# A change to a kernel

A Trainium2 kernel in raw Bass. Each change is traced through the code before it is run; then its result is given, and at the end why.

## The inputs

From the reference program:

~~~python
D_MODEL = 1024
BATCH = 1
SEQ = 256
DEPTH = 2
DEC_BATCH = 8
DEC_SEQ = 4
PAST_LEN = 1024
PAGE_SIZE = 128
N_EVEN = (DEPTH + 1) // 2
N_ODD = DEPTH // 2
H_A = 8
D_A = 64
Q_BLOCK = 128
MIX_A = H_A * D_A
H_B = 4
DK_B = 128
DV_B = 128
CONV_W = 4
DELTA_CHUNK = 64
CONV_DIM = H_B * (2 * DK_B + DV_B)
MIX_B = H_B * DV_B
MIX_EVEN = MIX_A + MIX_B
EVEN_WIDTHS = (MIX_A, MIX_A, MIX_A, H_A, CONV_DIM, H_B, H_B, MIX_B)
EVEN_PROJ = MIX_A * 3 + H_A + CONV_DIM + 2 * H_B + MIX_B
D_C = 2 * D_MODEL
H_C = 8
GD_C = D_C // H_C
CHUNK_C = 128
N_GROUPS = 4
EXPERTS_PER_GROUP = 8
N_EXPERTS = N_GROUPS * EXPERTS_PER_GROUP
TOP_K_INNER = 2
D_EXPERT = 256
EPS = 1e-6
kernel_name = 'fox_deltanet_gmlp_hmoe_step'
~~~

The reference program's inputs, by name, type and shape:

~~~text
x_prompt: float32 [1, 256, 1024]
x_sample: float32 [8, 4, 1024]
cache_k: float32 [1, 80, 128, 8, 64]
cache_v: float32 [1, 80, 128, 8, 64]
cache_logf: float32 [1, 80, 128, 8]
state_delta: float32 [1, 8, 4, 128, 128]
state_conv: float32 [1, 8, 3, 1536]
page_table: int32 [8, 8]
norm_mix: float32 [2, 1024]
norm_ffn: float32 [2, 1024]
norm_final: float32 [1024]
w_in_even: float32 [1, 1024, 3600]
w_out_even: float32 [1, 1024, 1024]
fox_forget_bias: float32 [1, 8]
dn_conv_w: float32 [1, 4, 1536]
dn_a_log: float32 [1, 4]
dn_dt_bias: float32 [1, 4]
dn_norm_w: float32 [1, 128]
w_in_odd: float32 [1, 1024, 4096]
gm_ln_w: float32 [1, 2048]
gm_ln_b: float32 [1, 2048]
gm_spatial_w: float32 [1, 8, 128, 128]
gm_spatial_b: float32 [1, 8, 128]
w_out_odd: float32 [1, 2048, 1024]
moe_router_group: float32 [2, 1024, 4]
moe_router_expert: float32 [2, 1024, 32]
moe_w_gate: float32 [2, 32, 1024, 256]
moe_w_up: float32 [2, 32, 1024, 256]
moe_w_down: float32 [2, 32, 256, 1024]
~~~

## The kernel

This version passes the check below. Parts that the changes do not touch are left out, as marked.

~~~python
from contextlib import ExitStack
import concourse.bass as bass
from concourse import mybir
F32 = mybir.dt.float32
I32 = mybir.dt.int32
ALU = mybir.AluOpType
ACT = mybir.ActivationFunctionType
AX = mybir.AxisListType
P = 128
D = 1024
KD = D // P
TP, NB, QS = 256, 8, 4
TS = NB * QS
T = TP + TS
TOK = [(0, 128), (128, 128), (256, TS)]
EPS = 1e-6
HA, DA = 8, 64
NPAIR = HA // 2
NPAGE, PG = 8, 128
HB, DB = 4, 128
CW = 4
NCT = 12
XC = (CW - 1) + TP + NB * (CW - 1 + QS)
XS = CW - 1 + TP
BIG = 1.0e30
NG, EG = 4, 8
# ... lines 27 to 29 left out
C = 96
ROUNDS = T // C
ITERS = ROUNDS * NG
SLOTS = 8
UNIT = 2048
EVEN_UNITS, ODD_UNITS, MOE_UNITS = 18, 24, 3 * EG
# ... lines 36 to 38 left out
SEMS = """x_loaded small_loaded pagetab_loaded consts ss_done rms_done h_ready hT_ps hT_done
 fz_ps fz_copied fz_abs  fz_ln fz_sig
 proj_ps proj_done w_used kv_ps kv_copied  cs_ps cs_copied cs27 cst_ps cst_done cw_ps cw_done
  conv_raw conv_done neglogf qz_ready
 pa_s_ps pa_max pa_exp pa_p pa_pt_ps pa_pt pa_o_ps pa_o
# ... lines 44 to 52 stand in the diff
    __getattr__ = dict.__getitem__
def build(nc, t):
    ctx = ExitStack()
    with ctx:
        def sb(name, shape, dt=F32):
            return ctx.enter_context(nc.sbuf_tensor(name, shape, dt))
        s = Named({n: ctx.enter_context(nc.semaphore(n)) for n in SEMS})
        s_w = [ctx.enter_context(nc.semaphore(f"w_slot{i}")) for i in range(SLOTS)]
        s_k = [ctx.enter_context(nc.semaphore(f"k_slot{i}")) for i in range(4)]
        s_v = [ctx.enter_context(nc.semaphore(f"v_slot{i}")) for i in range(4)]
        ps = ctx.enter_context(nc.psum_tensor("ps", [P, 8, 512], F32))
        x = sb("x", [P, 3, D])
        htok = sb("htok", [P, 3, D])
# ... lines 66 to 69 left out
        ident = sb("ident", [P, P])
# ... lines 71 to 75 left out
        rev = sb("rev", [P, NE])
        nw = sb("nw", [P, 5, KD])
        sm = sb("sm", [P, 520])
# ... lines 79 to 84 stand in the diff
        bsel = msk[:, 4, 0:NB]
        def col(i, n=1):
            return sm[:, i:i + n]
# ... lines 88 to 102 left out
        cwc = col(395, 48)
# ... lines 104 to 106 left out
        def wk(off, *dims):
            n = 1
            for d in dims:
                n *= d
            a = work[:, off:off + n]
            if len(dims) == 2:
                return a.rearrange("p (a b) -> p a b", a=dims[0])
            if len(dims) == 3:
                return a.rearrange("p (a b c) -> p a b c", a=dims[0], b=dims[1])
            return a
        qkT = wk(0, 8, T)
        xc = wk(2304, NCT, XC)
        cv = wk(6084, NCT, T)
        gT = wk(9540, HB, T)
        A = 10692
        qz = wk(A, NB * NPAIR, P)
        kring = wk(A + 4096, 4, 512)
        kpT = wk(A + 6144, 2, NPAIR, P)
        vring = wk(A + 7168, 4, 512)
        sS = wk(A + 9216, 1056)
# ... lines 127 to 135 stand in the diff
        ktok = htok[:, :, 0:512]
        vtok = htok[:, :, 512:1024]
        mixT = hT
        S0 = wk(0, NB * HB, P)
# ... lines 140 to 150 left out
        kdt = htok[:, :, 0:512].rearrange("p t (h e) -> p t h e", h=HB)
        vdt = htok[:, :, 512:1024].rearrange("p t (h e) -> p t h e", h=HB)
        kbe, vb, wkT, wv = dU, dMT, dT, dLT
# ... lines 154 to 160 stand in the diff
        uT = wk(6144, NU, T)
        lnw = wk(10752, DC)
# ... lines 163 to 170 left out
        M = 18496
# ... lines 172 to 177 left out
        av = wk(M + 2880, 2, FT, C)
        ysb = wk(M + 3264, D)
        rt = wk(M + 4288, 3, 212)
# ... lines 181 to 186 stand in the diff
        g8 = rt[:, :, 204:212]
        def bc(ap, shape):
            return ap.to_broadcast(shape)
        w_in = t["w_in_even"][0].rearrange("(p k) c -> p k c", k=KD)
        w_oe = t["w_out_even"][0].rearrange("(c p) d -> p c d", p=P)
# ... lines 192 to 198 stand in the diff
        def kview(u):
            return ring[:, u % SLOTS, :].rearrange("p (k c) -> p k c", k=KD)
        def cview(u):
            return ring[:, u % SLOTS, :].rearrange("p (c d) -> p c d", c=2)
        MOE0 = [EVEN_UNITS, EVEN_UNITS + ITERS * MOE_UNITS + ODD_UNITS]
# ... lines 204 to 209 stand in the diff
            for i, (r0, n) in enumerate(TOK):
                src = t["x_prompt"][0, r0:r0 + n, :] if i < 2 else t["x_sample"].rearrange("b q d -> (b q) d")
                sp.dma_start(x[0:n, i, :], src).then_inc(s.x_loaded, 16)
            def load(u, src, it=0):
                sp.dma_start(ring[:, u % SLOTS, :].rearrange("p (a b) -> p a b", a=src.shape[1]) if len(src.shape) == 3
                             else ring[:, u % SLOTS, :], src).then_inc(s_w[u % SLOTS], 16)
            def even_used(u):
                if u < 14:
                    sp.wait_ge(s.proj_ps, 2 * (u + 1))
                else:
                    sp.wait_ge(s.w_used, u - 13)
            def odd_used(j):
                if j < 8:
                    sp.wait_ge(s.gm_v_ps, 3 * (j + 1))
                elif j < 16:
                    sp.wait_ge(s.gm_u_ps, 2 * (j - 7))
                else:
                    sp.wait_ge(s.w_used, 4 + j - 15)
            def moe_used(layer, it, j):
                n = (it + layer * ITERS) * EG + j // 3 + 1
                sp.wait_ge((s.g_used, s.gu_ps, s.dn_used)[j % 3], n)
            def moe_load(layer, group, it, j):
                e = group * EG + j // 3
                w = (WG, WU, WD)[j % 3][layer, bass.ds(e, 1)]
                load(MOE0[layer] + j, w.rearrange("e (p k) f -> p (e k f)", p=P))
            for u in range(EVEN_UNITS):
# ... lines 236 to 241 stand in the diff
                        even_used(EVEN_UNITS - SLOTS + j)
# ... lines 243 to 250 stand in the diff
                            moe_used(layer, it, j - SLOTS)
                            if j < MOE_UNITS:
# ... lines 253 to 258 stand in the diff
                        if j < MOE_UNITS:
# ... lines 260 to 265 stand in the diff
                            moe_used(0, ITERS - 1, MOE_UNITS - SLOTS + j)
                        else:
                            odd_used(j - SLOTS)
                        load(ODD0 + j, odd_src[j])
            sp.wait_ge(s.fin_y, 3)
            sp.dma_start(t["y_prompt"][0, 0:P, :], htok[:, 0, :]).then_inc(s.out_misc, 16)
            sp.dma_start(t["y_prompt"][0, P:TP, :], htok[:, 1, :]).then_inc(s.out_misc, 16)
            sp.dma_start(t["y_sample"].rearrange("b q d -> (b q) d"), htok[0:TS, 2, :]).then_inc(s.out_misc, 16)
            sp.wait_ge(s.out_misc, 16 * 17)
        @block.gpsimd
        def _(pool):
            n = [0]
            def ch(ins):
                n[0] += 1
                ins.then_inc(s.pool_chain, 1)
                pool.wait_ge(s.pool_chain, n[0])
# ... lines 282 to 312 left out
            sel(bsel, [[QS, NB]], QS - 1, -1)
            ch(nc.gpsimd.iota(iota[:, 0, :], pattern=[[1, C]], base=0, channel_multiplier=0,
                              allow_small_or_imprecise_dtypes=True))
# ... lines 316 to 343 stand in the diff
            tr = nc.tensor.transpose
            def transpose_h(n):
# ... lines 346 to 368 left out
            for i, (r0, m) in enumerate(TOK):
                for k in range(KD):
# ... lines 371 to 376 stand in the diff
                if c >= 4:
                    pe.wait_ge(s.proj_done, c - 3)
# ... lines 379 to 382 left out
                last.then_inc(s.proj_ps, 1)
            pe.wait_ge(s.proj_done, 28)
            for j in range(6):
                i, (r0, m) = j // 2, TOK[j // 2]
                if j >= 3:
                    pe.wait_ge(s.kv_copied, j - 2)
                for c in range(4):
# ... lines 390 to 409 stand in the diff
                if h >= 2:
                    pe.wait_ge(s.pa_exp, 2 * (h - 1))
# ... lines 412 to 421 left out
                              skip_group_check=True)
                last.then_inc(s.pa_s_ps, 1)
# ... lines 424 to 429 stand in the diff
                    last = tr(ps[:, 2 + h % 2, P * j:P * (j + 1)], pP[:, h % 2, P * j:P * (j + 1)], ident[:, :])
                last.then_inc(s.pa_pt_ps, 1)
                pe.wait_ge(s.pa_pt, h + 1)
                if h >= 2:
                    pe.wait_ge(s.pa_o, h - 1)
# ... lines 435 to 444 left out
            pe.wait_ge(s.pa_o, HA)
            pe.wait_ge(s.qz_ready, 1)
            def k_transpose(n):
                pe.wait_ge(s_k[n % 4], 16 * (n // 4 + 1))
                if n >= 2:
                    pe.wait_ge(s.kt_done, n - 1)
                for c in range(NPAIR):
# ... lines 452 to 458 stand in the diff
                for pg in range(NPAGE):
                    lhs = lfx[:, pg, :]
# ... lines 461 to 469 left out
                for n in range(32 * grp, 32 * grp + 32):
                    if n < 32 * grp + 31:
                        k_transpose(n + 1)
                    b, pg = n // NPAGE, n % NPAGE
# ... lines 474 to 495 left out
                for n in range(32):
                    bl, pg = n // NPAGE, n % NPAGE
# ... lines 498 to 628 left out
            pe.wait_ge(s.dl_mixed, HB)
            pe.wait_ge(s.dl_su, 8)
            pe.wait_ge(s.dl_o, HB)
            out_proj(14, 4, 0)
            def moe(layer, n):
# ... lines 634 to 638 left out
                last.then_inc(s.rl_ps, 1)
                pe.wait_ge(s.rt_oh, layer + 1)
                for i, (r0, m) in enumerate(TOK):
                    for j in range(i + 1):
# ... lines 643 to 651 stand in the diff
                        for i, (r0, m) in enumerate(TOK):
                            last = mm(ps[:, k // 4, C * (k % 4):C * (k % 4 + 1)], htok[0:m, i, k::KD], pm[0:m, i, :],
                                      start=i == 0, stop=i == 2)
                    last.then_inc(s.hg_ps, 1)
# ... lines 656 to 659 left out
                    last.then_inc(s.gs_ps, 1)
                    for i, (r0, m) in enumerate(TOK):
                        last = tr(ps[0:C, 4, r0:r0 + m], pm[0:m, i, :], ident[0:m, 0:m])
                    last.then_inc(s.pt_ps, 1)
                    pe.wait_ge(s.hg_done, 2 * it + 2)
# ... lines 665 to 676 left out
                    for e in range(EG):
# ... lines 678 to 680 left out
                        for a in range(2):
# ... lines 682 to 688 left out
                            last.then_inc((s.g_used, s.gu_ps)[a], 1)
# ... lines 690 to 692 left out
                    pe.wait_ge(s.ysb_done, 2 * it + 2)
                    pe.wait_ge(s.gs_done, 2 * it + 2)
                    for j in range(6):
                        i, (r0, m) = j // 2, TOK[j // 2]
                        if j >= 4:
# ... lines 698 to 703 stand in the diff
            for j in range(8):
                wait_unit(pe, ODD0 + j)
# ... lines 706 to 752 left out
        def _(act):
            n = [0]
            A_ = nc.scalar.activation
            def ch(ins):
                n[0] += 1
                ins.then_inc(s.act_chain, 1)
                act.wait_ge(s.act_chain, n[0])
# ... lines 760 to 776 left out
            for dst, src in sl:
                act.dma_start(dst, src).then_inc(s.small_loaded, 16)
            def norm_stats(n_):
                for i, (r0, m) in enumerate(TOK):
                    A_(htok[0:m, i, :], x[0:m, i, :], ACT.Square,
                       accum_out=ss[0:m, 3 * n_ + i:3 * n_ + i + 1]).then_inc(s.ss_done, 1)
                act.wait_ge(s.ss_done, 3 * (n_ + 1))
                A_(rms[:, 3 * n_:3 * n_ + 3], ss[:, 3 * n_:3 * n_ + 3], ACT.Sqrt, scale=1.0 / D,
                   bias=epsb).then_inc(s.rms_done, 1)
# ... lines 786 to 820 stand in the diff
                    if i < 2:
                        dst = t[nm + "_prompt"][0, 0, r0:r0 + m].rearrange("l h d -> l (h d)")
# ... lines 823 to 836 stand in the diff
                    act.wait_ge(s.pa_pt_ps, h - 1)
                for qb, c0, nk in ((0, 0, P), (1, P, TP)):
                    j = 2 * h + qb
                    act.wait_ge(s.pa_max, 2 * h + 2)
                    A_(pP[:, h % 2, c0:c0 + nk], b[:, c0:c0 + nk], ACT.Exp, bias=pmax[:, j:j + 1],
# ... lines 842 to 847 stand in the diff
                    if m >= 2:
                        act.wait_ge(s.kpage_free, 4 + m - 1)
                    A_(kpT[:, m % 2], ps[:, 3 + m % 2, :].rearrange("p (c k) -> p c k", c=NPAIR),
                       ACT.Copy).then_inc(s.kt_done, 1)
                act.wait_ge(s.sa_max, grp + 1)
                A_(sS[:, 0:1056], ps[:, 0:3, :].rearrange("p a b -> p (a b)")[:, 0:1056], ACT.Exp, bias=pmax[:, 16 + grp:17 + grp],
                   accum_out=psm[:, 16 + grp:17 + grp]).then_inc(s.sa_exp, 1)
                act.wait_ge(s.sa_pt_ps, grp + 1)
                ch(A_(sPT[:, 0:8, :], ps[:, 5:7, :].rearrange("p a (b c) -> p (a b) c", c=P), ACT.Copy))
                A_(sPT[0:TS, 8, :], ps[0:TS, 7, 0:P], ACT.Copy).then_inc(s.sa_pt, 1)
            act.wait_ge(s.sa_o, 4)
# ... lines 859 to 863 left out
            for i in range(3):
                m = TOK[i][1]
                act.wait_ge(s.dl_R_ps, i + 1)
                src = ps[:, 3 + i, :].rearrange("p (h c) -> p h c", h=HB)[:, :, 0:m]
# ... lines 868 to 875 left out
            for h in range(HB):
                act.wait_ge(s.dl_o_ps, h + 1)
                A_(oT[:, h, :], ps[:, 6 + h % 2, 0:T], ACT.Copy).then_inc(s.dl_o, 1)
            act.wait_ge(s.dl_o, HB)
            A_(osq[:, :, :], oT[:, :, :], ACT.Square).then_inc(s.dl_osq, 1)
            for h in range(HB):
                act.wait_ge(s.dl_oss_ps, h + 1)
                A_(osq[:, h, :], ps[:, 2 + h, 0:T], ACT.Sqrt, scale=1.0 / DB, bias=epsb).then_inc(s.dl_orms, 1)
            act.wait_ge(s.dl_st_out, 1)
            act.dma_start(t["delta_prompt"][0, 0].rearrange("h k v -> k h v"), Sp[:, 1]).then_inc(s.out_misc, 16)
            act.wait_ge(s.dl_su, 8)
            act.dma_start(t["delta_sample"][0].rearrange("b h k v -> k (b h) v"), S0[:, :, :]).then_inc(s.out_misc, 16)
            def moe(layer, n_):
                act.wait_ge(s.x_new, 2 * layer + 1)
                norm_stats(n_)
                act.wait_ge(s.rt_e4x, 2 * layer + 1)
# ... lines 892 to 898 stand in the diff
                        A_(gs[:, 4 * e:4 * e + 4, :], ps[:, 6 + e, 0:4 * C].rearrange("p (e c) -> p e c", e=4),
                           ACT.Copy).then_inc(s.gs_done, 1)
                    act.wait_ge(s.pt_ps, it + 1)
                    A_(pmT[0:C, :], ps[0:C, 4, 0:T], ACT.Copy).then_inc(s.pt_done, 1)
                    for e in range(EG):
                        act.wait_ge(s.gu_ps, it * EG + e + 1)
                        if e >= 2:
                            act.wait_ge(s.act_done, it * EG + e - 1)
                        A_(sg[:, e % 2], ps[:, 2 + e % 2, 0:FT * C].rearrange("p (f c) -> p f c", f=FT),
                           ACT.Silu).then_inc(s.silu_done, 1)
# ... lines 909 to 914 stand in the diff
            act.dma_start(wsn[:, :, :], t["gm_spatial_w"][0].rearrange("h t s -> t h s")).then_inc(s.ws_loaded, 16)
            act.dma_start(bsr[0:1, :, 0:P], t["gm_spatial_b"]).then_inc(s.ws_loaded, 16)
# ... lines 917 to 923 left out
            for c in range(NU):
                act.wait_ge(s.gm_u_ps, c + 1)
                A_(uT[:, c, :], ps[:, c % 4, 0:T], ACT.Gelu).then_inc(s.gm_u, 1)
# ... lines 927 to 941 left out
        def _(dve):
            V = nc.vector
            n = [0]
            def ch(ins):
                n[0] += 1
                ins.then_inc(s.dve_chain, 1)
                dve.wait_ge(s.dve_chain, n[0])
            def norm(n_):
                dve.wait_ge(s.rms_done, n_ + 1)
# ... lines 951 to 955 left out
                    return
                for k in range(KD):
# ... lines 958 to 964 stand in the diff
            ch(V.memset(lss, 1.0))
            ch(V.memset(gcc[:, 2, :], 0.0))
            ch(V.memset(kdc[:, 2, :], 0.0))
            V.memset(sm[:, 58:62], 0.0).then_inc(s.fz_sig, 1)
# ... lines 969 to 971 left out
            for i, (r0, m) in enumerate(TOK):
                V.tensor_copy(fz3[0:m, i, :], ps[0:m, 4, 16 * i:16 * i + 16]).then_inc(s.fz_copied, 1)
            dve.wait_ge(s.fz_copied, 3)
# ... lines 975 to 987 left out
            ch(V.tensor_scalar(beta, fz1.rearrange("p (t c) -> p t c", t=3)[:, :, 0:4], 1.0, None, ALU.add))
            ch(V.reciprocal(beta, beta))
# ... lines 990 to 1037 stand in the diff
                    for qb, c0, nk in ((0, 0, P), (1, P, TP)):
                        j = 2 * h + qb
                        V.tensor_reduce(pmax[:, j:j + 1], ps[:, h % 2, c0:c0 + nk], AX.X, ALU.max, negate=True)\
# ... lines 1041 to 1046 left out
                                        ALU.mult).then_inc(s.pa_p, 1)
                if h:
                    g, o = h - 1, 64 * ((h - 1) % 2)
# ... lines 1050 to 1067 stand in the diff
                                AX.X, ALU.max, negate=True).then_inc(s.sa_max, 1)
                dve.wait_ge(s.sa_exp, grp + 1)
                ch(V.reciprocal(pinv[:, 16 + grp:17 + grp], psm[:, 16 + grp:17 + grp]))
                V.tensor_scalar(sS, sS, pinv[:, 16 + grp:17 + grp], None, ALU.mult).then_inc(s.sa_p, 1)
                dve.wait_ge(s.sa_o_ps, grp + 1)
                ov = ps[:, 7, 128:256].rearrange("p (b c j) -> p b c j", b=4, c=NPAIR)
                for e in range(2):
                    dst = mixT[64 * e:64 * e + 64, 0:NPAIR, TP + 16 * grp:TP + 16 * grp + 16]\
                        .rearrange("p c (b q) -> p b c q", b=4)
                    V.tensor_copy(dst, ov[64 * e:64 * e + 64, :, :, 4 * e:4 * e + 4]).then_inc(s.sa_o, 1)
            for j in range(8):
# ... lines 1079 to 1084 stand in the diff
                V.tensor_copy((ktok if j % 2 == 0 else vtok)[0:m, i, :], ps[0:m, j % 3, :]).then_inc(s.dl_tok, 1)
            dve.wait_ge(s.dl_cols_ps, 1)
# ... lines 1087 to 1098 left out
            for i in range(3):
# ... lines 1100 to 1102 left out
                for w, dst in ((0, dLT), (1, dQK)):
                    src = ps[0:m, w, :].rearrange("p (h c) -> p h c", h=HB)[:, :, 0:m]
# ... lines 1105 to 1164 left out
            dve.wait_ge(s.dl_o_ps, HB)
            for b in range(NB):
                V.tensor_scalar(vexp[0:TS, b, :], wv[0:TS, 2].rearrange("p h e -> p (h e)"), bsel[:, b:b + 1], None,
                                ALU.mult).then_inc(s.dl_vexp, 1)
# ... lines 1169 to 1174 left out
            for j in range(8):
                h, q = j // 2, j % 2
                dve.wait_ge(s.dl_su_ps, j + 1)
# ... lines 1178 to 1184 stand in the diff
                V.scalar_tensor_tensor(mixT[:, 4 + h, :], oT[:, h, :], onw, gT[:, h, :], ALU.mult,
                                       ALU.mult).then_inc(s.dl_mixed, 1)
# ... lines 1187 to 1200 left out
            def moe(layer, n_):
# ... lines 1202 to 1227 left out
                V.tensor_tensor(ex2, v2, v1, ALU.subtract).then_inc(s.rt_e4x, 1)
                dve.wait_ge(s.rt_exp2, 2 * layer + 2)
# ... lines 1230 to 1234 left out
                ch(V.tensor_tensor(oh2, oh2, bc(w2, [P, 3, NE]), ALU.mult))
                ch(V.tensor_tensor(oh1, oh1, oh2, ALU.add))
# ... lines 1237 to 1242 stand in the diff
                ch(V.tensor_scalar(rk2, rk, float(C), float((NG - 1) * C), ALU.is_gt, ALU.mult))
                ch(V.tensor_scalar(eq4, rk, float(2 * C), float((NG - 1) * C), ALU.is_gt, ALU.mult))
# ... lines 1245 to 1248 left out
                ch(last)
                ch(V.tensor_tensor(rk, rk, oh4, ALU.mult))
# ... lines 1251 to 1257 stand in the diff
                                        ALU.is_equal).then_inc(s.perm_ready, 1)
                    dve.wait_ge(s.hg_ps, it + 1)
                    for k in range(2):
                        V.tensor_tensor(hg[:, 4 * k:4 * k + 4, :], ps[:, k, 0:4 * C].rearrange("p (k c) -> p k c", k=4),
                                        bc(nw[:, n_, 4 * k:4 * k + 4].rearrange("p (k o) -> p k o", o=1), [P, 4, C]),
                                        ALU.mult).then_inc(s.hg_done, 1)
                    dve.wait_ge(s.gs_done, 2 * it + 2)
                    for e in range(EG):
                        dve.wait_ge(s.silu_done, it * EG + e + 1)
                        V.tensor_tensor(a1[:, e % 2], ps[:, 2 + e % 2, FT * C:2 * FT * C]
                                        .rearrange("p (f c) -> p f c", f=FT), sg[:, e % 2], ALU.mult)\
                            .then_inc(s.moe_chain, 1)
                        dve.wait_ge(s.moe_chain, it * (EG + 1) + e + 1)
                        if e >= 2:
                            dve.wait_ge(s.dn_used, it * EG + e - 1)
                        V.tensor_tensor(av[:, e % 2], a1[:, e % 2],
                                        bc(gs[:, e, :].rearrange("p (o c) -> p o c", o=1), [P, FT, C]),
                                        ALU.mult).then_inc(s.act_done, 1)
                    V.tensor_scalar(iota[:, 1, :], iota[:, 1, :], float(C), None, ALU.add).then_inc(s.moe_chain, 1)
                    for j in range(6):
                        i, (r0, m) = j // 2, TOK[j // 2]
                        xs = x[0:m, i, 512 * (j % 2):512 * (j % 2 + 1)]
                        dve.wait_ge(s.sc_ps, it * 6 + j + 1)
# ... lines 1281 to 1286 stand in the diff
            for h in range(HC):
                dve.wait_ge(s.ws_ps, 4 * (h // 4 + 1))
# ... lines 1289 to 1323 left out
            for i, (r0, m) in enumerate(TOK):
                V.tensor_tensor(htok[0:m, i, :], htok[0:m, i, :], work[0:m, 0:D], ALU.mult).then_inc(s.fin_y, 1)
OUTS = [("y_prompt", (1, TP, D)), ("y_sample", (NB, QS, D)), ("k_prompt", (1, 1, TP, HA, DA)),
# ... lines 1327 to 1329 left out
        ("conv_sample", (1, NB, CW - 1, NCT * P)), ("chunk_v", (1, NB, QS, DC))]
def kernel(**inputs):
# ... lines 1332 to 1338 stand in the diff
        arrays[f"in_{name}"] = a
        t[name] = nc.dram_tensor(f"in_{name}", a.shape, mybir.dt.from_np(a.dtype), kind="ExternalInput").ap()
    for name, shape in OUTS:
# ... lines 1342 to 1345 left out
~~~

## The check

Each version is built for the chip and then run in the instruction-level simulator with its race detector on. The run must end, and the outputs must be finite and agree with the reference within bounds. A version can fail by a data race, a semaphore race, a deadlock, NaN or inf, wrong values, a read of memory that it has not written, or a refusal by the build. The simulator fills memory that was never written with NaN and refuses most reads of bytes that still belong to an earlier tile. The race detector takes semaphore waits and drains, with what follows from them, as order. Queue order serves between TensorE's matmuls and transposes, except in the row-tile case below; on another engine it does not order a compute instruction's write after an earlier compute instruction's read, whatever the distance. It also counts as data races, when nothing orders them, two engines on one PSUM bank and 32-partition quadrant, reads included; two matmuls from different row tiles of one tiling mode into one bank and quadrant; and two Pool instructions in which different Q7 cores both read or both write the same 16 partitions, the cores being counted from each operand's start partition. A wait on an engine's compute instruction covers its earlier compute instructions. Most reads of SBUF or PSUM bytes last written under another tensor's name are refused, padding included.

## Change 1, to the kernel above

~~~diff
--- before.py
+++ after.py
@@ -44,9 +44,9 @@
  kpage_free vpage_free kt_ps kt_done ks_done bias_pages sa_s_ps sa_max sa_exp sa_p sa_pt_ps sa_pt sa_o_ps sa_o
  s0_loaded dl_sq dl_ss_ps dl_rms dl_qk dl_tok_ps dl_tok dl_R_ps dl_eR dl_cols_ps dl_cols dl_dt dl_dtx dl_kk_ps dl_kk
  dl_mt dl_u_ps dl_u dl_t_ps dl_t dl_scaled dl_w_ps dl_w dl_qdec dl_v1_ps dl_v1 dl_s_ps dl_s dl_vs_ps dl_vsT dl_vt_ps dl_vs
- dl_o_ps dl_o dl_osq dl_oss_ps dl_orms dl_gsilu dl_mixed dl_vexp dl_su_ps dl_su dl_st_out
+ dl_o_ps dl_o dl_osq dl_oss_ps dl_orms dl_mixed dl_vexp dl_su_ps dl_su dl_st_out
   x_new ws_loaded ws_ps ws_done wrep_ps wrep_done gm_v_ps gm_v gm_u_ps gm_u gm_sum gm_sq gm_rms gm_vn gm_bias
- gm_m_ps gm_m rl_ps  rt_e4x rt_exp2 rt_oh rank_ps rank_done
+ gm_m_ps gm_m rl_ps  rt_e4x rt_exp2 rt_oh rank_ps rank_done flag_ready
  perm_ready hg_ps hg_done gs_ps gs_done pt_ps pt_done g_used gu_ps silu_done act_done dn_used ysb_done sc_ps xadd
  fin_y nf_loaded  out_misc dve_chain act_chain pool_chain moe_chain """.split()
 class Named(dict):
@@ -79,6 +79,10 @@
         wsm = sb("wsm", [P, KD, 16])
         wr = sb("wr", [P, 2, KD, NG + NE])
         ptab = sb("ptab", [1, NB * NPAGE], I32)
+        flag = sb("flag", [1, 2], I32)
+        lfp = sb("lfp", [P, 2, NPAGE, 32])
+        cs27 = sb("cs27", [P, NCT, 27])
+        cst = sb("cst", [27, NCT * P])
         lfn = sb("lfn", [TS, P])
         ut, one = cum[:, 384:512], cum[:, 512:640]
         same, utS, negTS, negQS = (msk[:, i, :] for i in range(4))
@@ -127,9 +131,7 @@
         sPT = wk(A + 10272, 9, P)
         pP = wk(A + 11424, 2, 384)
         pPT = wk(A + 12192, 2, 384)
-        vT = wk(A, 4, T)
-        cs27 = wk(A + 1152, NCT, 27)
-        cst = wk(A + 1500, NCT * P)
+        vT = wk(A + 11424, 4, T)
         craw = wk(A + 7168, NCT, XC)
         scin = wk(A + 10948, NCT * P)
         cwr = wk(A + 12484, P)
@@ -154,7 +156,6 @@
         dsq = wk(A, 8, T)
         osq = wk(A + 6144, HB, T)
         vsT = wk(A + 1536, HB * TS)
-        lfp = wk(A + 12448, NPAGE, 32)
         eg = wk(A + 12704, 2, P)
         lfx = wk(A + 11424, NPAGE, P)
         vrow = wk(0, 3, DC)
@@ -181,6 +182,7 @@
         lg = rt[:, :, 0:36]
         d4, e4, eq4, oh4, pos = rt[:, :, 36:40], rt[:, :, 40:44], rt[:, :, 44:48], rt[:, :, 48:52], rt[:, :, 52:53]
         m4, s4, mr, v1, v2, w1, w2, ex2 = (rt[:, :, 53 + i:54 + i] for i in range(8))
+        gmax = rt[0:1, 0, 75:76]
         rk, rk2 = rt[:, :, 62:66], rt[:, :, 66:70]
         pen = rt[:, :, 70:74]
         lem, eqa, oh1, oh2 = (rt[:, :, 76 + 32 * i:108 + 32 * i] for i in range(4))
@@ -192,7 +194,7 @@
         w_io = t["w_in_odd"][0].rearrange("(p k) c -> p k c", k=KD)
         w_oo = t["w_out_odd"][0].rearrange("(c p) d -> p c d", p=P)
         WG, WU, WD = t["moe_w_gate"], t["moe_w_up"], t["moe_w_down"]
-        COLS = [c * 256 for c in range(6)] + [1544 + c * 256 for c in range(6)] + [3088, 3344]
+        COLS = [1544 + c * 256 for c in range(6)] + [3088, 3344] + [c * 256 for c in range(6)]
         even_src = [w_in[:, :, c:c + 256] for c in COLS] + [w_oe[:, 2 * i:2 * i + 2, :] for i in range(4)]
         odd_src = [w_io[:, :, DC + 256 * i:DC + 256 * (i + 1)] for i in range(8)] \
             + [w_io[:, :, 256 * i:256 * (i + 1)] for i in range(8)] + [w_oo[:, 2 * i:2 * i + 2, :] for i in range(8)]
@@ -204,6 +206,13 @@
         ODD0 = EVEN_UNITS + ITERS * MOE_UNITS
         def wait_unit(eng, u, it=0):
             eng.wait_ge(s_w[u % SLOTS], 16 * (u // SLOTS + 1) + it * (16 * MOE_UNITS // SLOTS))
+        def more(eng, layer):
+            eng.wait_ge(s.flag_ready, layer + 1)
+            return eng.value_load(flag[0:1, layer:layer + 1], min_val=0, max_val=1)
+        def skip_rounds(eng, layer, *counts):
+            for sm_, per in counts:
+                eng.wait_ge(sm_, (layer * ITERS + NG) * per)
+                eng.sem_inc(sm_, (ITERS - NG) * per)
         block = ctx.enter_context(nc.Block())
         @block.sync
         def _(sp):
@@ -236,6 +245,20 @@
                 if u >= SLOTS:
                     even_used(u - SLOTS)
                 load(u, even_src[u])
+            sp.wait_ge(s.pagetab_loaded, 16)
+            for grp in range(2):
+                for free, landed, cache, dst in ((s.kpage_free, s_k, t["cache_k"][0], kring),
+                                                 (s.vpage_free, s_v, t["cache_v"][0], vring)):
+                    with sp.Fori(0, 4) as bl:
+                        for pg in range(NPAGE):
+                            page = sp.value_load(ptab[0:1, bass.ds(bl * NPAGE + (grp * 32 + pg), 1)], min_val=0,
+                                                 max_val=cache.shape[0] - 1)
+                            sp.wait_ge(free, bl * NPAGE + (grp * 32 + pg + 1))
+                            sp.dma_start(dst[:, pg % 4, :], cache[bass.ds(page, 1)]
+                                         .rearrange("a r h d -> r (a h d)")).then_inc(landed[pg % 4], 16)
+            sp.wait_ge(s.sa_o, 4)
+            sp.wait_ge(s.pa_o, HA)
+            sp.dma_start(S0[:, :, :], t["state_delta"][0].rearrange("b h k v -> k (b h) v")).then_inc(s.s0_loaded, 16)
             for layer in range(2):
                 for j in range(SLOTS):
                     if layer == 0:
@@ -243,8 +266,7 @@
                     else:
                         odd_used(ODD_UNITS - SLOTS + j)
                     moe_load(layer, 0, 0, j)
-                for r in range(ROUNDS):
-                    last = r == ROUNDS - 1
+                def first_groups(r):
                     with sp.Fori(0, NG - 1) as g:
                         it = g + r * NG
                         for j in range(SLOTS, MOE_UNITS + SLOTS):
@@ -253,6 +275,7 @@
                                 moe_load(layer, g, it, j)
                             else:
                                 moe_load(layer, g + 1, it + 1, j - MOE_UNITS)
+                def last_group(r, last):
                     it = r * NG + NG - 1
                     for j in range(SLOTS, MOE_UNITS + (0 if last else SLOTS)):
                         moe_used(layer, it, j - SLOTS)
@@ -260,6 +283,18 @@
                             moe_load(layer, NG - 1, it, j)
                         else:
                             moe_load(layer, 0, it + 1, j - MOE_UNITS)
+                first_groups(0)
+                with sp.If(more(sp, layer) > 0):
+                    last_group(0, False)
+                    for r in range(1, ROUNDS):
+                        first_groups(r)
+                        last_group(r, r == ROUNDS - 1)
+                with sp.Else():
+                    last_group(0, True)
+                    for k in range(SLOTS):
+                        u = MOE0[layer] + NG * MOE_UNITS - SLOTS + k
+                        wait_unit(sp, u)
+                        sp.sem_inc(s_w[u % SLOTS], 16 * (ITERS - NG) * MOE_UNITS // SLOTS)
                 if layer == 0:
                     for j in range(ODD_UNITS):
                         if j < SLOTS:
@@ -316,28 +351,14 @@
             nc.gpsimd.iota(rev[:, :], pattern=[[-1, NE]], base=NE, channel_multiplier=0,
                            allow_small_or_imprecise_dtypes=True).then_inc(s.consts, 1)
             pool.wait_ge(s.pagetab_loaded, 16)
-            ck, cvv, cl = t["cache_k"][0], t["cache_v"][0], t["cache_logf"][0]
-            pool.wait_ge(s.pa_o, HA)
+            cl = t["cache_logf"][0]
             for grp in range(2):
-                if grp == 1:
-                    pool.wait_ge(s.sa_s_ps, 1)
                 with pool.Fori(0, 4) as bl:
                     for pg in range(NPAGE):
                         page = pool.value_load(ptab[0:1, bass.ds(bl * NPAGE + (grp * 32 + pg), 1)], min_val=0,
                                                max_val=cl.shape[0] - 1)
-                        pool.dma_start(lfp[:, pg, bass.ds(bl * 8, 8)],
+                        pool.dma_start(lfp[:, grp, pg, bass.ds(bl * 8, 8)],
                                        cl[bass.ds(page, 1)].rearrange("a r h -> r (a h)")).then_inc(s.bias_pages, 16)
-                for free, landed, cache, dst in ((s.kpage_free, s_k, ck, kring), (s.vpage_free, s_v, cvv, vring)):
-                    with pool.Fori(0, 4) as bl:
-                        for pg in range(NPAGE):
-                            page = pool.value_load(ptab[0:1, bass.ds(bl * NPAGE + (grp * 32 + pg), 1)], min_val=0,
-                                                   max_val=cl.shape[0] - 1)
-                            pool.wait_ge(free, bl * NPAGE + (grp * 32 + pg + 1))
-                            pool.dma_start(dst[:, pg % 4, :], cache[bass.ds(page, 1)]
-                                           .rearrange("a r h d -> r (a h d)")).then_inc(landed[pg % 4], 16)
-            pool.wait_ge(s.sa_o, 4)
-            pool.wait_ge(s.pa_o, HA)
-            pool.dma_start(S0[:, :, :], t["state_delta"][0].rearrange("b h k v -> k (b h) v")).then_inc(s.s0_loaded, 16)
         @block.tensor
         def _(pe):
             mm = nc.tensor.matmul
@@ -371,6 +392,10 @@
                     last = mm(ps[0:m, 4, 16 * i:16 * i + 16], hT[:, k, r0:r0 + m], wsm[:, k, :],
                               start=k == 0, stop=k == KD - 1)
             last.then_inc(s.fz_ps, 1)
+            tr(ps[:, 6, 0:48], cwr[0:48, :], ident[0:48, 0:48]).then_inc(s.cw_ps, 1)
+            for c in range(NCT):
+                last = tr(ps[:, 5, 24 * c:24 * (c + 1)], scin[0:24, P * c:P * (c + 1)], ident[0:24, 0:24])
+            last.then_inc(s.cs_ps, 1)
             for c in range(28):
                 if c % 2 == 0:
                     wait_unit(pe, c // 2)
@@ -390,20 +415,14 @@
                     src = qkT[:, 4 + c, r0:r0 + m] if j % 2 == 0 else vT[:, c, r0:r0 + m]
                     last = tr(ps[0:m, j % 3, P * c:P * (c + 1)], src, ident[:, :])
                 last.then_inc(s.kv_ps, 1)
-            pe.wait_ge(s.fz_copied, 3)
-            tr(ps[:, 4, 320:368], cwr[0:48, :], ident[0:48, 0:48]).then_inc(s.cw_ps, 1)
+            pe.wait_ge(s.cs27, 2)
+            pe.wait_ge(s.cs_copied, 1)
+            pe.wait_ge(s.cw_done, 1)
             for c in range(NCT):
-                last = tr(ps[:, 5, 24 * c:24 * (c + 1)], scin[0:24, P * c:P * (c + 1)], ident[0:24, 0:24])
-            last.then_inc(s.cs_ps, 1)
-            pe.wait_ge(s.cs27, 2)
-            pe.wait_ge(s.kv_copied, 6)
-            for c in range(NCT):
-                last = tr(ps[0:27, c // 4, P * (c % 4):P * (c % 4 + 1)], cs27[:, c, :], ident[:, :])
+                last = tr(ps[0:27, 5 + c // 4, P * (c % 4):P * (c % 4 + 1)], cs27[:, c, :], ident[:, :])
             last.then_inc(s.cst_ps, 1)
             pe.wait_ge(s.neglogf, 1)
-            pe.wait_ge(s.cst_done, 1)
-            pe.wait_ge(s.cs_copied, 1)
-            pe.wait_ge(s.cw_done, 1)
+            pe.wait_ge(s.kv_copied, 6)
             def pa_scores(h):
                 pr, o = h // 2, 64 * (h % 2)
                 b = ps[:, h % 2, :]
@@ -424,6 +443,8 @@
             def pa_out(h):
                 pr = h // 2
                 pe.wait_ge(s.pa_p, 2 * (h + 1))
+                if h == 1:
+                    pe.wait_ge(s.cst_done, 1)
                 if h >= 2:
                     pe.wait_ge(s.pa_pt, h - 1)
                 for j in range(3):
@@ -452,7 +473,7 @@
                     last = tr(ps[:, 3 + n % 2, P * c:P * (c + 1)], kring[:, n % 4, P * c:P * (c + 1)], ident[:, :])
                 last.then_inc(s.kt_ps, 1)
             for grp in range(2):
-                pe.wait_ge(s.bias_pages, 16 * 32 * (grp + 1))
+                pe.wait_ge(s.bias_pages, 16 * 64)
                 pe.wait_ge(s.ks_done, grp + 1)
                 if grp:
                     pe.wait_ge(s.sa_exp, 1)
@@ -643,9 +664,12 @@
                         n_ = TOK[j][1]
                         last = mm(ps[0:m, 5, 4 * i:4 * i + 4], (ut if j == i else one)[0:n_, 0:m], oh4[0:n_, j, :],
                                   start=j == 0, stop=j == i)
+                for j in range(3):
+                    n_ = TOK[j][1]
+                    last = mm(ps[0:1, 5, 16:20], one[0:n_, 0:1], oh4[0:n_, j, :], start=j == 0, stop=j == 2)
                 last.then_inc(s.rank_ps, 1)
                 pe.wait_ge(s.rank_done, layer + 1)
-                with pe.Fori(0, ITERS) as li:
+                def iteration(li):
                     it = li + layer * ITERS
                     pe.wait_ge(s.perm_ready, 3 * it + 3)
                     for k in range(KD):
@@ -698,6 +722,14 @@
                             pe.wait_ge(s.xadd, it * 6 + j - 3)
                         mm(ps[0:m, (0, 1, 6, 7)[j % 4], :], pmT[0:C, r0:r0 + m], ysb[0:C, 512 * (j % 2):512 * (j % 2 + 1)],
                            start=True, stop=True).then_inc(s.sc_ps, 1)
+                with pe.Fori(0, NG) as li:
+                    iteration(li)
+                with pe.If(more(pe, layer) > 0):
+                    with pe.Fori(NG, ITERS) as li:
+                        iteration(li)
+                with pe.Else():
+                    skip_rounds(pe, layer, (s.hg_ps, 1), (s.gs_ps, 1), (s.pt_ps, 1), (s.g_used, EG), (s.gu_ps, EG),
+                                (s.dn_used, EG), (s.sc_ps, 6))
             moe(0, 1)
             pe.wait_ge(s.xadd, 6 * ITERS)
             transpose_h(2)
@@ -786,35 +818,39 @@
             act.wait_ge(s.x_loaded, 48)
             act.wait_ge(s.fz_sig, 1)
             norm_stats(0)
-            for c in range(28):
-                act.wait_ge(s.proj_ps, c + 1)
-                b = ps[:, c % 4, :]
-                if c < 8:
-                    A_(qkT[:, c, :], b[:, 0:T], ACT.Copy, scale=DA ** -0.5 if c < 4 else 1.0).then_inc(s.proj_done, 1)
-                elif c < 12:
-                    A_(vT[:, c - 8, :], b[:, 0:T], ACT.Copy).then_inc(s.proj_done, 1)
-                elif c < 24:
-                    A_(xc[:, c - 12, 3:XS], b[:, 0:TP], ACT.Copy)
-                    A_(xc[:, c - 12, XS:XC].rearrange("p (b w) -> p b w", b=NB)[:, :, 3:7],
-                       b[:, TP:T].rearrange("p (b w) -> p b w", b=NB), ACT.Copy).then_inc(s.proj_done, 1)
-                else:
-                    A_(gT[:, c - 24, :], b[:, 0:T], ACT.Copy).then_inc(s.proj_done, 1)
-            act.wait_ge(s.proj_done, 28)
             act.wait_ge(s.fz_abs, 1)
             ch(A_(fa, fa, ACT.Exp, scale=-1.0))
             ch(A_(expa, alog, ACT.Exp))
             ch(A_(fz1.rearrange("p (t c) -> p t c", t=3)[:, :, 0:4], fz3[:, :, 12:16], ACT.Exp, scale=-1.0))
             A_(fb, fa, ACT.Ln, bias=1.0).then_inc(s.fz_ln, 1)
-            A_(cs27[:, :, 0:24].rearrange("p c (b w) -> p c b w", b=NB),
-               xc[:, :, XS:XC].rearrange("p c (b w) -> p c b w", b=NB)[:, :, :, 4:7], ACT.Copy).then_inc(s.cs27, 1)
-            A_(cs27[:, :, 24:27], xc[:, :, TP:TP + 3], ACT.Copy).then_inc(s.cs27, 1)
-            for c in range(NCT):
+            def silu_conv(c):
                 act.wait_ge(s.conv_raw, c + 1)
                 A_(cv[:, c, 0:TP], craw[:, c, 0:TP], ACT.Silu)
                 A_(cv[:, c, TP:T].rearrange("p (b w) -> p b w", b=NB),
-                   craw[:, c, XS:XS + NB * 7].rearrange("p (b w) -> p b w", b=NB)[:, :, 0:4], ACT.Silu).then_inc(s.conv_done, 1)
-            for h in range(HB):
-                A_(gT[:, h, :], gT[:, h, :], ACT.Silu).then_inc(s.dl_gsilu, 1)
+                   craw[:, c, XS:XS + NB * 7].rearrange("p (b w) -> p b w", b=NB)[:, :, 0:4],
+                   ACT.Silu).then_inc(s.conv_done, 1)
+            for c in range(28):
+                act.wait_ge(s.proj_ps, c + 1)
+                b = ps[:, c % 4, :]
+                if c < 12:
+                    A_(xc[:, c, 3:XS], b[:, 0:TP], ACT.Copy)
+                    A_(xc[:, c, XS:XC].rearrange("p (b w) -> p b w", b=NB)[:, :, 3:7],
+                       b[:, TP:T].rearrange("p (b w) -> p b w", b=NB), ACT.Copy).then_inc(s.proj_done, 1)
+                elif c < 16:
+                    A_(gT[:, c - 12, :], b[:, 0:T], ACT.Silu).then_inc(s.proj_done, 1)
+                elif c < 24:
+                    A_(qkT[:, c - 16, :], b[:, 0:T], ACT.Copy, scale=DA ** -0.5 if c < 20 else 1.0)\
+                        .then_inc(s.proj_done, 1)
+                else:
+                    A_(vT[:, c - 24, :], b[:, 0:T], ACT.Copy).then_inc(s.proj_done, 1)
+                if 2 <= c < 14:
+                    silu_conv(c - 2)
+                if c == 14:
+                    act.wait_ge(s.proj_done, NCT)
+                    A_(cs27[:, :, 0:24].rearrange("p c (b w) -> p c b w", b=NB),
+                       xc[:, :, XS:XC].rearrange("p c (b w) -> p c b w", b=NB)[:, :, :, 4:7], ACT.Copy)\
+                        .then_inc(s.cs27, 1)
+                    A_(cs27[:, :, 24:27], xc[:, :, TP:TP + 3], ACT.Copy).then_inc(s.cs27, 1)
             act.wait_ge(s.kv_copied, 6)
             for i, (r0, m) in enumerate(TOK):
                 for nm, src in (("k", ktok), ("v", vtok)):
@@ -823,14 +859,9 @@
                     else:
                         dst = t[nm + "_sample"][0].rearrange("b l h d -> (b l) (h d)")
                     act.dma_start(dst, src[0:m, i, :]).then_inc(s.out_misc, 16)
-            act.wait_ge(s.neglogf, 1)
             for i, (r0, m) in enumerate(TOK):
                 dst = t["logf_prompt"][0, 0, r0:r0 + m] if i < 2 else t["logf_sample"][0].rearrange("b l h -> (b l) h")
                 act.dma_start(dst, lf[0:m, i, :]).then_inc(s.out_misc, 16)
-            act.wait_ge(s.cst_done, 1)
-            act.dma_start(t["conv_sample"][0].rearrange("b w c -> (b w) c"), cst[0:24, :]).then_inc(s.out_misc, 16)
-            act.dma_start(t["conv_prompt"][0, 0], cst[24:27, :]).then_inc(s.out_misc, 16)
-            act.wait_ge(s.conv_done, NCT)
             for h in range(HA):
                 b = ps[:, h % 2, :]
                 if h >= 2:
@@ -842,6 +873,9 @@
                        accum_out=psm[:, j:j + 1]).then_inc(s.pa_exp, 1)
                 act.wait_ge(s.pa_pt_ps, h + 1)
                 A_(pPT[:, h % 2, :], ps[:, 2 + h % 2, 0:384], ACT.Copy).then_inc(s.pa_pt, 1)
+            act.wait_ge(s.cst_done, 1)
+            act.dma_start(t["conv_sample"][0].rearrange("b w c -> (b w) c"), cst[0:24, :]).then_inc(s.out_misc, 16)
+            act.dma_start(t["conv_prompt"][0, 0], cst[24:27, :]).then_inc(s.out_misc, 16)
             for grp in range(2):
                 for m in range(32 * grp, 32 * grp + 32):
                     act.wait_ge(s.kt_ps, m + 1)
@@ -892,7 +926,7 @@
                 A_(e4, d4, ACT.Exp).then_inc(s.rt_exp2, 1)
                 act.wait_ge(s.rt_e4x, 2 * layer + 2)
                 A_(ex2, ex2, ACT.Exp).then_inc(s.rt_exp2, 1)
-                with act.Fori(0, ITERS) as li:
+                def iteration(li):
                     it = li + layer * ITERS
                     act.wait_ge(s.gs_ps, it + 1)
                     for e in range(2):
@@ -909,6 +943,13 @@
                     act.wait_ge(s.dn_used, (it + 1) * EG)
                     for hf in range(2):
                         A_(ysb[0:C, 512 * hf:512 * (hf + 1)], ps[0:C, 4 + hf, :], ACT.Copy).then_inc(s.ysb_done, 1)
+                with act.Fori(0, NG) as li:
+                    iteration(li)
+                with act.If(more(act, layer) > 0):
+                    with act.Fori(NG, ITERS) as li:
+                        iteration(li)
+                with act.Else():
+                    skip_rounds(act, layer, (s.gs_done, 2), (s.pt_done, 1), (s.silu_done, EG), (s.ysb_done, 2))
             moe(0, 1)
             act.wait_ge(s.x_new, 2)
             norm_stats(2)
@@ -958,7 +999,9 @@
                     dve.wait_ge(s.hT_ps, KD * n_ + k + 1)
                     V.tensor_scalar(hT[:, k, :], ps[:, k % 4, 0:T], nw[:, n_, k:k + 1], None,
                                     ALU.mult).then_inc(s.hT_done, 1)
-            ch(V.memset(sm[:, 0:46], 1.0))
+            V.memset(sm[:, 0:46], 1.0).then_inc(s.kpage_free, 4)
+            dve.wait_ge(s.kpage_free, 4)
+            ch(V.memset(htok[:, 2, :], 0.0))
             ch(V.memset(epsb, EPS))
             ch(V.memset(epsq, EPS * DB))
             ch(V.memset(fz, 0.0))
@@ -990,48 +1033,44 @@
             V.tensor_copy(lfn[0:TS, :].rearrange("p (b h q) -> p b h q", b=4, h=HA),
                           bc(nlf[0:TS, 2, :].rearrange("p (b h q) -> p b h q", b=1, q=1), [TS, 4, HA, QS]))\
                 .then_inc(s.neglogf, 1)
-            for j in range(6):
-                i, (r0, m) = j // 2, TOK[j // 2]
-                dve.wait_ge(s.kv_ps, j + 1)
-                V.tensor_copy((ktok if j % 2 == 0 else vtok)[0:m, i, :], ps[0:m, j % 3, :]).then_inc(s.kv_copied, 1)
             dve.wait_ge(s.cw_ps, 1)
-            V.tensor_copy(cwc, ps[:, 4, 320:368]).then_inc(s.cw_done, 1)
+            V.tensor_copy(cwc, ps[:, 6, 0:48]).then_inc(s.cw_done, 1)
             dve.wait_ge(s.cs_ps, 1)
             for c in range(NCT):
                 last = V.tensor_copy(xc[:, c, XS:XC].rearrange("p (b w) -> p b w", b=NB)[:, :, 0:3],
                                      ps[:, 5, 24 * c:24 * c + 24].rearrange("p (b w) -> p b w", b=NB))
             last.then_inc(s.cs_copied, 1)
-            dve.wait_ge(s.cst_ps, 1)
-            V.tensor_copy(cst[0:27, :], ps[0:27, 0:3, :].rearrange("p a b -> p (a b)")).then_inc(s.cst_done, 1)
             dve.wait_ge(s.cw_done, 1)
             dve.wait_ge(s.cs_copied, 1)
-            dve.wait_ge(s.proj_done, 28)
             W_ = XC - 3
-            for w in range(CW):
-                for c in range(NCT):
+            for c in range(NCT):
+                dve.wait_ge(s.proj_done, c + 1)
+                for w in range(CW):
                     sc = cwc[:, w * NCT + c:w * NCT + c + 1]
                     src = xc[:, c, w:w + W_]
                     if w == 0:
-                        last = V.tensor_scalar(craw[:, c, 0:W_], src, sc, None, ALU.mult)
+                        ch(V.tensor_scalar(craw[:, c, 0:W_], src, sc, None, ALU.mult))
+                    elif w < CW - 1:
+                        ch(V.scalar_tensor_tensor(craw[:, c, 0:W_], src, sc, craw[:, c, 0:W_], ALU.mult, ALU.add))
                     else:
-                        last = V.scalar_tensor_tensor(craw[:, c, 0:W_], src, sc, craw[:, c, 0:W_], ALU.mult, ALU.add)
-                    if w == CW - 1:
-                        last.then_inc(s.conv_raw, 1)
-                    elif c == NCT - 1:
-                        ch(last)
-            dve.wait_ge(s.kv_copied, 6)
-            dve.wait_ge(s.cst_done, 1)
-            dve.wait_ge(s.out_misc, 16 * 11)
+                        V.scalar_tensor_tensor(craw[:, c, 0:W_], src, sc, craw[:, c, 0:W_], ALU.mult, ALU.add)\
+                            .then_inc(s.conv_raw, 1)
             ch(V.memset(qz[:, :, :], 0.0))
+            dve.wait_ge(s.proj_done, 20)
             for b in range(NB):
                 for c in range(NPAIR):
                     for e in range(2):
                         o = 32 * (b % 4) + 8 * c + 4 * e
                         last = V.tensor_copy(qz[64 * e:64 * e + 64, NPAIR * b + c, o:o + QS],
                                              qkT[64 * e:64 * e + 64, c, TP + QS * b:TP + QS * (b + 1)])
-            last.then_inc(s.kpage_free, 4)
+            ch(last)
             dve.wait_ge(s.conv_done, NCT)
-            ch(V.memset(cwc[:, 0:1], 0.0))
+            V.memset(sm[:, 500:501], 0.0).then_inc(s.vpage_free, 4)
+            for j in range(6):
+                i, (r0, m) = j // 2, TOK[j // 2]
+                dve.wait_ge(s.kv_ps, j + 1)
+                V.tensor_copy((ktok if j % 2 == 0 else vtok)[0:m, i, :], ps[0:m, j % 3, :]).then_inc(s.kv_copied, 1)
+            dve.wait_ge(s.neglogf, 1)
             for h in range(HA + 1):
                 if h < HA:
                     dve.wait_ge(s.pa_s_ps, h + 1)
@@ -1050,18 +1089,19 @@
                     dve.wait_ge(s.pa_o_ps, h)
                     V.tensor_copy(mixT[o:o + 64, g // 2, 0:TP], ps[o:o + 64, 4 + g % 2, 0:TP]).then_inc(s.pa_o, 1)
                     if h == 1:
-                        V.memset(cwc[:, 0:1], 0.0).then_inc(s.vpage_free, 4)
+                        dve.wait_ge(s.cst_ps, 1)
+                        V.tensor_copy(cst[0:27, :], ps[0:27, 5:8, :].rearrange("p a b -> p (a b)")).then_inc(s.cst_done, 1)
             for g in range(2):
                 last = V.tensor_copy(eg[0:TS, g, :].rearrange("p (b h q) -> p b h q", b=4, h=HA),
                                      bc(ident[0:TS, 16 * g:16 * g + 16].rearrange("p (b h q) -> p b h q", h=1, q=QS),
                                         [TS, 4, HA, QS]))
             last.then_inc(s.qz_ready, 1)
             for grp in range(2):
-                dve.wait_ge(s.bias_pages, 16 * 32 * (grp + 1))
+                dve.wait_ge(s.bias_pages, 16 * 64)
                 if grp:
                     dve.wait_ge(s.sa_s_ps, 1)
                 V.tensor_scalar(lfx[:, :, :].rearrange("p n (b q) -> p (n b) q", q=QS),
-                                bc(lfp[:, :, :].rearrange("p n (b q) -> p (n b) q", q=1), [P, NPAGE * 32, QS]),
+                                bc(lfp[:, grp].rearrange("p n (b q) -> p (n b) q", q=1), [P, NPAGE * 32, QS]),
                                 -1.0, None, ALU.mult).then_inc(s.ks_done, 1)
                 dve.wait_ge(s.sa_s_ps, grp + 1)
                 V.tensor_reduce(pmax[:, 16 + grp:17 + grp], ps[:, 0:3, :].rearrange("p a b -> p (a b)")[:, 0:1056],
@@ -1079,6 +1119,7 @@
                 dve.wait_ge(s.dl_rms, j + 1)
                 ch(V.reciprocal(dsq[:, j, :], dsq[:, j, :]))
                 V.tensor_tensor(cv[:, j, :], cv[:, j, :], dsq[:, j, :], ALU.mult).then_inc(s.dl_qk, 1)
+            dve.wait_ge(s.out_misc, 16 * 11)
             for j in range(6):
                 i, (r0, m) = j // 2, TOK[j // 2]
                 dve.wait_ge(s.dl_tok_ps, j + 1)
@@ -1178,7 +1219,6 @@
                 V.tensor_tensor(S04[:, 4 * q:4 * q + 4, h, :], S04[:, 4 * q:4 * q + 4, h, :],
                                 ps[:, j % 2, :].rearrange("p (b e) -> p b e", b=4), ALU.add).then_inc(s.dl_su, 1)
             dve.wait_ge(s.dl_orms, HB)
-            dve.wait_ge(s.dl_gsilu, HB)
             ch(V.reciprocal(osq, osq))
             ch(V.tensor_tensor(oT, oT, osq, ALU.mult))
             for h in range(HB):
@@ -1237,6 +1277,8 @@
                 ch(V.tensor_tensor(oh2[:, :, 0:16], oh1[:, :, 0:16], oh1[:, :, 16:32], ALU.add))
                 ch(V.tensor_tensor(g8, oh2[:, :, 0:8], oh2[:, :, 8:16], ALU.add))
                 dve.wait_ge(s.rank_ps, layer + 1)
+                ch(V.tensor_reduce(gmax, ps[0:1, 5, 16:20], AX.X, ALU.max))
+                V.tensor_scalar(flag[:, layer:layer + 1], gmax, float(C), None, ALU.is_gt).then_inc(s.flag_ready, 1)
                 ch(V.memset(rk, 0.0))
                 for i, (r0, m) in enumerate(TOK):
                     ch(V.tensor_copy(rk[0:m, i, :], ps[0:m, 5, 4 * i:4 * i + 4]))
@@ -1251,7 +1293,7 @@
                 ch(V.tensor_reduce(pos, rk, AX.X, ALU.add))
                 V.tensor_copy(iota[:, 1, :], iota[:, 0, :]).then_inc(s.rank_done, 1)
                 dve.wait_ge(s.rank_done, layer + 1)
-                with dve.Fori(0, ITERS) as li:
+                def iteration(li):
                     it = li + layer * ITERS
                     for i, (r0, m) in enumerate(TOK):
                         V.tensor_scalar(pm[0:m, i, :], iota[0:m, 1, :], pos[0:m, i, :], None,
@@ -1281,6 +1323,13 @@
                         V.tensor_tensor(xs, xs, ps[0:m, (0, 1, 6, 7)[j % 4], :], ALU.add).then_inc(s.xadd, 1)
                     dve.wait_ge(s.moe_chain, it * (EG + 1) + EG + 1)
                     dve.wait_ge(s.xadd, it * 6 + 6)
+                with dve.Fori(0, NG) as li:
+                    iteration(li)
+                with dve.If(more(dve, layer) > 0):
+                    with dve.Fori(NG, ITERS) as li:
+                        iteration(li)
+                with dve.Else():
+                    skip_rounds(dve, layer, (s.perm_ready, 3), (s.hg_done, 2), (s.moe_chain, EG + 1), (s.act_done, EG), (s.xadd, 6))
                 V.memset(cwc[:, 0:1], 0.0).then_inc(s.x_new, 1)
             moe(0, 1)
             norm(2)
@@ -1332,7 +1381,7 @@
     import numpy as np
     import concourse.bacc as bacc
     from concourse.bass_utils import run_bass_kernel_spmd
-    nc = bacc.Bacc("TRN2", target_bir_lowering=False, num_devices=1)
+    nc = bacc.Bacc("TRN2", target_bir_lowering=False, num_devices=1, dynamic_dma_scratch_size=2048)
     arrays, t = {}, {}
     for name, value in inputs.items():
         a = np.ascontiguousarray(value)
~~~

### Trace

1. Hunks in order.
   - SEMS: `dl_gsilu` goes and `flag_ready` comes.
   - Buffers: `flag`, `lfp`, `cs27`, `cst` become tensors of their own. `vT` moves to A+11424, and `gmax` is rt column 75.
   - `COLS` is reordered (conv, gate, q, k, v). `more` and `skip_rounds` are added.
   - SP takes over the K/V pages and the S0 load, and its MoE loads get If/Else. Pool keeps only the logf pages.
   - PE: cw/cs transposes move early to banks 6 and 5, cst goes to banks 5 to 7, a group count goes to bank 5 columns 16:20, and the MoE loop is split.
   - ACT: sigmoid chain first, convolution SiLU inside the projection loop, gate SiLU at copy, cst DMAs late.
   - DVE: early `kpage_free`, htok memset, per-channel convolution, flag, If/Else, moved `out_misc` wait.
   - `dynamic_dma_scratch_size=2048`.

2. Projection order. Conv starts at 1544 (1536+8), gate at 3088, q/k/v at 0. So c 0..11 is conv, 12..15 gate, 16..19 q, 20..23 k, 24..27 v. The ACT branches use c, c-12, c-16, c-24, with the q scale for c<20. DVE reads q after `dve.wait_ge(s.proj_done, 20)`. All indices agree.

3. Can the projection and convolution wait on each other for ever? At c=2 ACT waits for conv_raw 1. DVE needs proj_done 1, already given, plus cw_ps and cs_ps, which PE issues before the projections. At c=13 `silu_conv(11)` needs proj_done 12, given at c=11. Of ACT, PE needs only proj_done c-3. DVE then waits for proj_done 20 and conv_done 12, both of which ACT reaches without DVE. The earlier `act.wait_ge(s.fz_abs, 1)` needs only fz_ps, which also precedes the projections. No cycle.

4. The craw updates: w=0, 1, 2 go through `ch`, so each next read waits on the chain; w=3 raises conv_raw. ACT's highest read index is 259+49+3=311, inside the 312 columns written. cs27 waits for proj_done 12 and reads sample columns 4:7 and prompt columns 256..258, all written by ACT. DVE's cs copy writes only columns 0:3 of each sample window, disjoint from these.

5. Overlaps of moved `vT`, A+11424..12576: scin ends at 12484 and cwr is 12484..12612. PE's scin and cwr transposes precede the projections, and ACT writes vT after proj_ps 25 or more; a wait on an engine's compute instruction covers its earlier compute instructions. pP and pPT overlap vT too; ACT writes them after `act.wait_ge(s.kv_copied, 6)`, which follows the vT transposes. Closed.

6. Are scin and cwr loaded before the earlier PE read? The PE's small-load wait is left out. The fz matmul just ahead already reads wsm and hT, and hT depends on the small nw table. Nothing printed shows a gap.

7. Bank 5 and 6 traffic. DVE copies them before cw_done and cs_copied, and PE waits for both before cst goes into banks 5..7. `pa_out(0)` uses bank 4, whose fz read precedes neglogf. `pa_out(1)` uses bank 5 and waits for cst_done. DVE raises that at h=1 after pa_o_ps 1, which `pa_out(0)` gives. `pa_out(1)` also needs pa_p 4, produced earlier in the same DVE trip. No cycle and no bank overlap. ACT starts the cst DMAs after the heads, behind cst_done.

8. Early K pages. `V.memset(sm[:, 0:46], 1.0).then_inc(s.kpage_free, 4)` lets SP fill four kring slots (A+4096..6144) once the even weights are issued. qz ends at A+4096; craw starts at A+7168; vT, cs27 and cst are elsewhere. No printed buffer in use then occupies kring. Page 4 needs kpage_free 5, which only consumption can add. V pages go over craw (A+7168..9216), but vpage_free comes after conv_done 12, so the SiLU reads are done. Loads alternate K32, V32, K32, V32, as before.

9. SP as one queue: could pages block weights the PE needs? All 18 even units are issued first. MoE units follow S0, and nothing before sa_o needs them. S0 still waits for sa_o 4 and pa_o 8.

10. lfp: 64 DMAs of 128 rows by 8 values fill [grp, pg, 32] completely. DVE, which reads it, waits for 16*64, and each grp has its own part of lfp, so the removed sa_s_ps wait guarded a reuse that no longer exists.

11. logf output: the removed `act.wait_ge(s.neglogf, 1)` is replaced in effect by kv_copied 6, whose DVE instructions stand after the lf work. out_misc 11 is 6 k/v + 3 logf + 2 cst, and DVE now waits for it immediately before dl_tok overwrites htok. The gate SiLU reaches DVE through dl_orms from the same engine. The htok memset is chained before fz_sig, which ACT awaits before writing htok.

12. Suspicion: does the dummy `sm[:, 500:501]` overwrite a live column? The layout past cwc (395..442) is partly left out. This cannot be decided from the printed lines.

13. Flag. The count matmul clears accumulation bits in bank 5, but the rank groups are finished and, as the Trainium skill states, the bits are cleared and not the data. rank_ps is raised by the last count matmul. `gmax` column 75 lies between pen (70:74) and lem (76). The reduce is chained; flag is then written at partition 0 and flag_ready raised. Each layer has its own column. Ranks above C start a second round, and a group's count over 96 is exactly `is_gt C` on the largest rank, given that the following code tests `rk > C` with the same encoding. Skipping rounds 1 and 2 otherwise loses no token.

14. Semaphore totals in Else. ITERS=12, NG=4. For g_used in layer 0: wait 32, add 64, total 96; in layer 1: wait (12+4)*8=128, add 64, total 192. moe_chain: wait 36, add 72, total 108. xadd: wait 24, add 48, total 72, which PE awaits. PE lists hg, gs, pt, g_used, gu, dn, sc; ACT gs_done, pt_done, silu, ysb; DVE perm, hg_done, chain, act, xadd. Every printed counter of the loop is present. Each add follows a wait for all real increments of that semaphore, so no wait can pass on the wrong ones.

15. SP Else: u=18+96-8+k=106+k. `wait_unit` confirms the eight final loads, then each slot gets 16*8*24/8=384, that is 24 skipped loads. Odd unit 0 is 18+288=306, slot 2, wait 16*39. Real loads there through unit 106 number 14, plus 24 skipped makes 38, plus the new one 39. Its overwrite awaits a used counter that PE raises after the real uses. Consistent, and layer 1 repeats it from 330.

16. Space: lfp 2048 + cs27 1296 + cst 6144 + flag 8 bytes is about 9.5 KB, while scratch shrinks from 16 KiB to 2 KiB. Pool's remaining DMAs are small, about nine descriptors a side per engine each. The skill does not say how a smaller ring is reclaimed; some risk stays.

17. Weighing: the riskiest new access is SP's early kring write, closed by the moved vT, cs27 and cst leaving that range untouched, with qz ending at A+4096. The skip totals close exactly. What remains is the unseen column 500 and the reduced scratch. The forecast is a pass.

Verdict before the run: it passes the check (chance of passing: 76 in 100).

### Result

The version passed the check.

## Why change 1 passed

A near version failed with a data race:

~~~text
PsumBankConflict: PSUM bank conflict (core 0): DVE READ(ps) and the earlier PE WRITE(ps) both use PSUM bank 0, partitions 0-31, and nothing orders them: the earlier instruction is PE instruction #347 and engine DVE is only synchronized with PE instructions through #340.
Prior Instruction I-3054 :  PE Matmult out=[dt.float32@ps_set+256:[[4096, 128], [1, 128]]] in=[dt.float32@negq_set:[[128, 128], [1, 128]], dt.float32@ident_set:[[128, 128], [1, 128]]] start_tensor_calc=False stop_tensor_calc=True tile_size=(128, 128) tile_position=(0, 0)  update:S[pa_s_ps]++1
[cut]
~~~

From that version to this one:

~~~diff
--- before.py
+++ after.py
@@ -1091,5 +1091,5 @@
                     if h == 1:
                         dve.wait_ge(s.cst_ps, 1)
-                        V.tensor_copy(cst[0:27, :], ps[0:27, 0:3, :].rearrange("p a b -> p (a b)")).then_inc(s.cst_done, 1)
+                        V.tensor_copy(cst[0:27, :], ps[0:27, 5:8, :].rearrange("p a b -> p (a b)")).then_inc(s.cst_done, 1)
             for g in range(2):
                 last = V.tensor_copy(eg[0:TS, g, :].rearrange("p (b h q) -> p b h q", b=4, h=HA),
@@ -1120,4 +1120,5 @@
                 ch(V.reciprocal(dsq[:, j, :], dsq[:, j, :]))
                 V.tensor_tensor(cv[:, j, :], cv[:, j, :], dsq[:, j, :], ALU.mult).then_inc(s.dl_qk, 1)
+            dve.wait_ge(s.out_misc, 16 * 11)
             for j in range(6):
                 i, (r0, m) = j // 2, TOK[j // 2]
~~~

The easiest place to break was the conv-state copy, now made inside the head loop. PE writes `ps[0:27, 5 + c // 4, ...]`, banks 5 to 7, and DVE reads the same banks with `ps[0:27, 5:8, :]` after cst_ps. Heads then use banks 0 and 1 for scores, 2 and 3 for transposed probabilities, 4 and 5 for outputs. Only bank 5 is shared, and `pa_out(1)` waits for cst_done before writing it.

The near version differs in the read that the message concerns: `ps[0:27, 0:3, :]`. At h=1 DVE then read score banks while PE ran ahead. The message names bank 0, partitions 0-31, a Matmult that updates pa_s_ps, PE #347 against synchronization through #340. Likely it is head 2, the even head whose scores need pa_exp 2 and not cst_done. The data would also have come from the wrong banks (not run). The near version also lacks `dve.wait_ge(s.out_misc, 16 * 11)` before the dl_tok copies; the message does not report that, and without it no printed line orders those writes to htok after the k/v output DMAs (not run).

In the kernel before the change, the same `0:3` read was safe: PE wrote banks 0 to 2 and waited for `pe.wait_ge(s.cst_done, 1)` before the scores.

The rule is in the check and the message: two engines on one bank and quadrant need an order. The Trainium skill says such a collision is a hardware error. The simulator pass settles nothing about the chip.

The trace in hindsight. The forecast was right. Step 7 decided it, through cst_done before `pa_out(1)`, but it wrote "no bank overlap" without quoting the `5:8` read, the line the near version had wrong.

Step 3 is false in "both of which ACT reaches without DVE": conv_done needs conv_raw 12 from DVE, which DVE has raised by then. Step 17 credits "the moved vT, cs27 and cst" for the free kring; at their old places they ended at A+3036, below A+4096. Their move clears qz.

The counts in steps 14 to 16 recompute. Step 6 rested on left-out loads and step 12 on left-out columns. The pass shows no failure in the simulator from column 500 or the 2048 scratch; it shows nothing about the chip.

To carry over. When a PSUM result moves to other banks and its copy moves into a later loop, check that the reader names the writer's banks and that each bank the loop reuses waits for the copy.
